# A change to a kernel

A Trainium2 kernel in raw Bass. Each change is traced through the code before it is run; then its result is given, and at the end why.

## The inputs

From the reference program:

~~~python
D_MODEL = 1024
BATCH = 1
SEQ = 512
DEPTH = 2
N_A = DEPTH // 2
N_B = DEPTH - N_A
POOL_WINDOWS = (2, 4, 8, 16)
POOL_GROUP = D_MODEL // len(POOL_WINDOWS)
N_HEADS = 16
HEAD_DIM = 64
N_KV_GROUPS = 4
HEADS_PER_GROUP = N_HEADS // N_KV_GROUPS
CMP_STRIDE = 16
CMP_LEN = 2 * CMP_STRIDE
CMP_HIDDEN = 128
SLC_BLOCK = 64
N_SELECT = 16
WINDOW = 512
Q_BLOCK = 64
N_BRANCH = 3
ROPE_THETA = 500000.0
ROT_DIM = HEAD_DIM // 4
D_FF = 2816
CONV_W = 3
PLE_DIM = 256
EPS = 1e-6
NEG = -1e30
FORCE_SCORE = 1e4
N_Q_HEADS = 8
N_KV_HEADS = 2
GROUP = N_Q_HEADS // N_KV_HEADS
WINDOW_2 = 128
ATTN_BLOCK = WINDOW_2
Q_WIDTH = N_Q_HEADS * HEAD_DIM
KV_WIDTH = N_KV_HEADS * HEAD_DIM
NUM_BUCKETS = 32
MAX_DISTANCE = 128
CONV_CHANNELS = D_MODEL // 2
CONV_WIDTH = 31
EVEN_IN = Q_WIDTH + 2 * KV_WIDTH + 2 * CONV_CHANNELS
EVEN_CAT = Q_WIDTH + CONV_CHANNELS
LRU_WIDTH = D_MODEL
LRU_HEADS = 8
LRU_BLOCK = LRU_WIDTH // LRU_HEADS
LRU_CONV_WIDTH = 4
RG_LRU_C = 8.0
RMS_EPS = 1e-6
LN_EPS = 1e-5
def setup_inputs(seed=0):
    out = dict(first_inputs(seed))
    for name, value in second_inputs(seed + 1).items():
        if name != "x":
            out[name + "_2"] = value
    return out
def setup_inputs(seed=0):
    import zlib
    import numpy as np
    out = dict(_drawn_inputs(seed))
    spreads = {}
    factors = {'norm_kv': 4.431,
     'cmp_pos_k': 8.0,
     'ffn_conv_b': 2.669,
     'norm_ple': 5.079,
     'norm_ffn1_2': 4.685,
     'norm_mix_2': 3.375,
     'norm_ffn2_2': 5.568,
     'attn_sinks_2': 27.675,
     'conv_ln_g_2': 22.066,
     'conv_ln_b_2': 22.727,
     'gate_a_b_2': 47.764,
     'gate_x_b_2': 31.503,
     'norm_final_2': 22.041,
     'conv_b_b_2': 8.0,
     'lru_conv_b_2': 4.387,
     'rel_bias_2': 3.17}
    for name, (base, spread) in spreads.items():
        noise = np.random.default_rng([zlib.crc32(name.encode()), seed]).standard_normal(out[name].shape)
        drawn = base * np.exp(spread * noise) if base else spread * noise
        out[name] = jnp.asarray(drawn.astype(out[name].dtype))
    for name, factor in factors.items():
        out[name] = (out[name] * factor).astype(out[name].dtype)
    return out
~~~

## The kernel

This version passes the check below. Parts that the changes do not touch are left out, as marked.

~~~python
from contextlib import ExitStack
import concourse.bass as bass
import numpy as np
from concourse import mybir
F32 = mybir.dt.float32
F32R = mybir.dt.float32r
BF16 = mybir.dt.bfloat16
I32 = mybir.dt.int32
ALU = mybir.AluOpType
ACT = mybir.ActivationFunctionType
AX = mybir.AxisListType.X
P = 128
T = 512
NT = T // P
D = 1024
ND = D // P
DFF = 2816
NF = DFF // P
HALF_F = NF // 2
SLOT = 16
# ... lines 21 to 25 left out
POOL_WINDOWS = (2, 4, 8, 16)
# ... lines 27 to 31 left out
TAPS = 31
PAD = 3
CC = 4
# ... lines 35 to 64 left out
J0, TILES, SEGS_BEFORE = {}, [], [0]
for _name, _jobs, _tiles, _segs in STAGES:
    J0[_name] = len(TILES)
# ... lines 68 to 73 left out
PREPS = ["up0", "ple0", "kv", "up1", "ple1", "final1", "up2", "mixe", "up3", "up4", "mixo", "up5", "final2"]
GAIN = {"up0": "ffn0", "ple0": "ple0", "kv": "kv", "up1": "ffn1", "ple1": "ple1", "up2": "ffn2", "mixe": "mixe",
        "up3": "ffn3", "up4": "ffn4", "mixo": "mixo", "up5": "ffn5"}
PREP_OF = {n: i for i, n in enumerate(PREPS)}
# ... lines 78 to 93 left out
        STAGE_ORDER.append("attn")
    if _name == "ple1":
        STAGE_ORDER.append("final1")
STAGE_ORDER.append("final2")
NEXT_PREP = {"pool": "up0", "down0": "ple0", "ple0": "kv", "wout0": "up1", "down1": "ple1", "ple1": "final1",
# ... lines 99 to 104 stand in the diff
                 ("pv", 1), ("qk", 3), ("turn", 3), ("pv", 2))
T_ORDER = (0, 2, 3, 1)
USES = ((0,), (1,), (2, 3))
SLOTS = 4
CS_BANKS = (2, 3, 4, 7)
# ... lines 110 to 120 left out
def x_before(prep):
    return ND * PREP_OF[prep]
# ... lines 123 to 132 left out
def build(nc, a, stop_after=None):
    with ExitStack() as ctx:
        def sb(name, shape, dt=F32, to=ctx):
            return to.enter_context(nc.sbuf_tensor(name, shape, dt))
        def sem(name):
            return ctx.enter_context(nc.semaphore(name))
# ... lines 139 to 145 left out
        w_raw = [sb(f"w_raw{s}", [P, SLOT * P]) for s in range(2)]
        w_hi = [sb(f"w_hi{s}", [P, SLOT * P], F32R) for s in range(2)]
        w_lo = [sb(f"w_lo{s}", [P, SLOT * P], F32R) for s in range(2)]
# ... lines 149 to 151 left out
        taps_in = sb("taps_in", [P, 2, PAD + T])
# ... lines 153 to 155 left out
        silu_g = sb("silu_g", [P, T])
        hid = sb("hid", [P, 2, T])
        ones = sb("ones", [P, P])
        ident = sb("ident", [P, P])
        eps = sb("eps", [P, 2])
# ... lines 161 to 168 stand in the diff
            act_lo = sb("act_lo", [P, NF, T], F32R, to=part)
        with ExitStack() as part:
            p_hi = sb("p_hi", [P, 2, T], F32R, to=part)
            p_lo = sb("p_lo", [P, 2, T], F32R, to=part)
            ple_t = sb("ple_t", [P, 2, T], to=part)
# ... lines 174 to 231 left out
            sp4 = sb("sp4", [P, ND], to=part)
            sp8 = sb("sp8", [P, ND], to=part)
            expv = sb("expv", [P, 4, T], to=part)
            lt = sb("lt", [P, 6, ND], to=part)
        bank = [ctx.enter_context(nc.psum_tensor(f"bank{i}", [P, T], F32)) for i in range(8)]
# ... lines 237 to 243 stand in the diff
        ident_set = sem("ident_set")
        seg_done = sem("seg_done")
        acc_free = sem("acc_free")
        x_ready = sem("x_ready")
        h_hi_done, h_lo_done = sem("h_hi_done"), sem("h_lo_done")
        sq_done, sq_added = sem("sq_done"), sem("sq_added")
        stat_done, root_done, rs_done = sem("stat_done"), sem("root_done"), sem("rs_done")
        seeded, tapped, silu_done, hid_done = sem("seeded"), sem("tapped"), sem("silu_done"), sem("hid_done")
        act_hi_done, act_lo_done = sem("act_hi_done"), sem("act_lo_done")
# ... lines 253 to 259 stand in the diff
        h2_hi_done, h2_lo_done = sem("h2_hi_done"), sem("h2_lo_done")
        kvc_done = sem("kvc_done")
        rot_done, cos_mul, sin_mul, roped = sem("rot_done"), sem("cos_mul"), sem("sin_mul"), sem("roped")
        rs_turned, rs_col_done = sem("rs_turned"), sem("rs_col_done")
# ... lines 264 to 289 left out
        def col(name, m):
            at = VC[name] + m
            return vec[:, at:at + 1] if isinstance(at, int) else vec[:, bass.ds(at, 1)]
        enabled = STAGE_ORDER if stop_after is None else STAGE_ORDER[:STAGE_ORDER.index(stop_after) + 1]
        n_jobs = max([J0[s] + JOBS_OF[s] for s in enabled if s in J0])
        def job_tiles(j):
            return TILES[j] * P
        block = ctx.enter_context(nc.Block())
        @block.sync
# ... lines 299 to 311 stand in the diff
                n = JOBS_OF[stage]
                if n < 8:
                    for q in range(n):
                        load(stage, q, q)
# ... lines 316 to 325 stand in the diff
                    sp.dma_start(taps_in[:, :, PAD:], a["p"][l]).then_inc(p_loaded, 16)
                if stage == "ple0" and "kproj" in enabled:
                    sp.wait_ge(w_lo_done, J0["ple0"] + 4)
                    for i, n in enumerate(("cmp_w1_k", "cmp_w1_v")):
                        sp.dma_start(cw1[:, i], a[n]).then_inc(aux_loaded, 16)
                    for i, n in enumerate(("cmp_w2_k", "cmp_w2_k", "cmp_w2_v")):
                        sp.dma_start(cw2[:, i], a[n]).then_inc(aux_loaded, 16)
                    for i, n in enumerate(("cmp_pos_k", "cmp_pos_v")):
                        sp.dma_start(cpos[:, i], a[n]).then_inc(aux_loaded, 16)
                    sp.dma_start(rot[:], a["consts"][:, P:2 * P]).then_inc(aux_loaded, 16)
                    sp.dma_start(mask_bf[:], a["mask_bf"]).then_inc(aux_loaded, 16)
                    sp.dma_start(cmask[:], a["cmask"]).then_inc(aux_loaded, 16)
                    sp.dma_start(pos_i[:], a["positions"].broadcast_to([P, T])).then_inc(pos_loaded, 16)
                if stage == "ein":
                    sp.wait_ge(seg_done, SEG0["ein"])
                    sp.dma_start(sinks[:], a["sinks"].broadcast_to([P, 8])).then_inc(e_loaded, 16)
                    sp.dma_start(relb[:], a["rel_bias"]).then_inc(e_loaded, 16)
                    sp.dma_start(onehot[:], a["onehot"]).then_inc(e_loaded, 16)
                    sp.dma_start(outside[:], a["outside"]).then_inc(e_loaded, 16)
                    sp.dma_start(flip[:], a["consts"][:, 2 * P:3 * P]).then_inc(e_loaded, 16)
                if stage == "einv":
                    sp.wait_ge(diag_vec, 1)
                    sp.dma_start(scratch.ap().rearrange("(h d) -> h d", h=8), diag[:]).then_inc(diag_out, 16)
                    sp.wait_ge(diag_out, 16)
                    spread = bass.AP(tensor=scratch.ap().tensor, offset=0, ap=[[1, P], [BLOCK_F + 1, 8], [1, 2 * P]])
                    sp.dma_start(ebias[:], spread).then_inc(diag_in, 16)
            if stop_after is None:
                for m in range(ND):
                    sp.wait_ge(out_ready, m + 1)
                    sp.dma_start(a["out"][m], x[:, m, :]).then_inc(stored, 16)
                sp.wait_ge(stored, 16 * ND)
            else:
                sp.wait_ge(x_ready, x_before(NEXT_PREP[stop_after]) + ND)
                sp.dma_start(a["out"].rearrange("m p t -> p m t"), x[:]).then_inc(stored, 16)
                sp.wait_ge(stored, 16)
        @block.tensor
        def _(pe):
# ... lines 363 to 366 left out
            def tile_of(slot, n):
                return w_hi[slot][:, n * P:(n + 1) * P], w_lo[slot][:, n * P:(n + 1) * P]
            def stats(prep):
                n = PREP_OF[prep]
                if n == 0:
                    pe.wait_ge(const_set, 3)
                pe.wait_ge(sq_added, 9 * (n + 1))
                pe.matmul(bank[STAT][:], ones[:], sq_sum[:], start=True, stop=True).then_inc(stat_done, 1)
            def up(n):
                stage = f"up{n}"
                def body(i):
                    for u in range(2):
                        f, slot = 2 * i + u, (J0[stage] + u) % 2
                        pe.wait_ge(w_lo_done, J0[stage] + f + 1)
                        for g in range(2):
                            pe.wait_ge(acc_free, FREE0[stage] + 2 * f + g - 3)
                            for k in range(ND):
                                if u == 0 and g == 0:
                                    pe.wait_ge(h_lo_done, H_COUNT[stage] + k + 1)
# ... lines 386 to 392 stand in the diff
                stage, nxt = f"down{n}", NEXT_PREP[f"down{n}"]
                pe.wait_ge(acc_free, FREE0[stage])
                def body(i):
                    for u in range(4):
                        m, half, slot = 2 * i + u // 2, u % 2, (J0[stage] + u) % 2
                        pe.wait_ge(w_lo_done, J0[stage] + 4 * i + u + 1)
                        if half == 0:
                            pe.wait_ge(x_ready, x_before(nxt) + m - 1)
# ... lines 401 to 405 left out
                        mm.then_inc(seg_done, 1)
                pairs(pe, ND // 2, body)
            def ple(l):
                stage = f"ple{l}"
                stats(stage)
                def body(i):
                    for u in range(2):
                        m, slot = 2 * i + u, (J0[stage] + u) % 2
                        pe.wait_ge(w_lo_done, J0[stage] + m + 1)
# ... lines 415 to 419 left out
                        mm.then_inc(seg_done, 1)
# ... lines 421 to 424 left out
                        mm.then_inc(seg_done, 1)
                pairs(pe, ND // 2, body)
            def dense(stage, q, hi, lo, ready, base, residual=None, after=None, chunks=ND, banks=4):
                j = J0[stage] + q
                pe.wait_ge(w_lo_done, j + 1)
                for g in range(2):
                    n = 2 * q + g
                    if residual is None:
                        pe.wait_ge(acc_free, FREE0[stage] + n + 1 - banks)
                    elif n >= 4:
                        pe.wait_ge(x_ready, x_before(residual) + n - 3)
                    for k in range(ND):
                        if n == 0 and k < chunks:
                            pe.wait_ge(ready, base + k + 1)
                        mm = three(bank[n % banks][:], *tile_of(j % 2, g * ND + k), hi[:, k], lo[:, k], k == 0, k == ND - 1)
                    mm.then_inc(seg_done, 1)
# ... lines 441 to 448 left out
            def turn_rs(count):
                pe.wait_ge(rs_done, count)
                for t in range(NT):
                    mm = pe.transpose(bank[MISC][:, t * P:(t + 1) * P], rs[:, t * P:(t + 1) * P], ident[:])
                mm.then_inc(rs_turned, 1)
            def pool():
                def windows(m):
                    g, out = m // 2, bank[4 + m % 4]
                    if m >= 4:
# ... lines 458 to 467 stand in the diff
                    if m >= 4:
                        pe.wait_ge(x_ready, m - 3)
                    for k in range(2):
                        if m % 2 == 0:
                            pe.wait_ge(pool_lo_done, m + k + 1)
# ... lines 473 to 483 stand in the diff
                        windows(2 * g + 4)
                        windows(2 * g + 5)
            def attention_inputs():
                def after_key(n):
                    if n == 0:
                        stats("kv")
                    if n >= 5:
                        rotate(n - 5)
                pe.wait_ge(aux_loaded, 16 * 10)
                for q in range(4):
                    dense("kproj", q, h_hi, h_lo, h_lo_done, H_COUNT["kv"], after=after_key)
                turn_rs(PREP_OF["kv"] + 1)
                for q in range(2):
                    j = J0["vproj"] + q
                    pe.wait_ge(w_lo_done, j + 1)
                    for kk in range(4):
                        k = 4 * q + kk
                        for t in range(NT):
                            if k == 0:
                                pe.wait_ge(acc_free, FREE0["vproj"] + t - 3)
                            cols = slice(t * P, (t + 1) * P)
                            w = slice(kk * T, (kk + 1) * T)
                            mm = three(bank[t][:], h_hi[:, k, cols], h_lo[:, k, cols], w_hi[j % 2][:, w],
                                       w_lo[j % 2][:, w], k == 0, k == ND - 1)
                            if k == ND - 1 or (k == 3 and t == NT - 1):
                                mm.then_inc(seg_done, 1)
# ... lines 510 to 512 left out
                pe.wait_ge(w_lo_done, j + 1)
                pe.wait_ge(h2_lo_done, ND)
                pe.wait_ge(acc_free, FREE0["gates"] - 1)
                for k in range(ND):
                    w = slice(k * 3 * NH, (k + 1) * 3 * NH)
                    mm = three(bank[2][0:3 * NH, :], w_hi[j % 2][:, w], w_lo[j % 2][:, w], h2_hi[:, k], h2_lo[:, k],
                               k == 0, k == ND - 1)
                mm.then_inc(seg_done, 1)
# ... lines 521 to 531 left out
                for t in range(NT):
                    mm = pe.transpose(bank[3][:, t * 3 * NH:(t + 1) * 3 * NH], sq[0:3 * NH, t * P:(t + 1) * P],
                                      ident[0:3 * NH, 0:3 * NH])
                mm.then_inc(seg_done, 1)
# ... lines 536 to 544 left out
                pe.matmul(bank[MISC][:, 0:NG * NC], cw2[:, 0:2].rearrange("p a d -> p (a d)"),
                          taps_in[:, 0, PAD:PAD + NG * NC], start=True, stop=True)
                for g in range(NG):
                    at = PAD + g * P
                    mm = pe.matmul(bank[MISC][:, P + g * HD:P + (g + 1) * HD], taps_in[:, 1, at:at + P], cw2[:, 2],
# ... lines 550 to 565 left out
            def attention():
                spare = 1 - J0["wout0"] % 2
                p_hi_ring, p_lo_ring = w_hi[spare], w_lo[spare]
# ... lines 569 to 607 left out
                def pv(u, x):
# ... lines 609 to 615 left out
                    for kb in USES[x]:
                        at = n % SLOTS * T + use_at(x, kb)
                        wide = slice(at, at + (NT - kb) * P)
# ... lines 619 to 654 left out
            def even():
# ... lines 656 to 661 left out
                pe.wait_ge(w_lo_done, j + 1)
# ... lines 663 to 665 left out
                mm.then_inc(seg_done, 1)
                for t in range(NT):
# ... lines 668 to 673 left out
                    mm.then_inc(seg_done, 1)
# ... lines 675 to 728 left out
            def odd():
# ... lines 730 to 745 left out
                pe.wait_ge(w_lo_done, J0["lgate"] + 1)
                pe.wait_ge(root_done, PREP_OF["mixo"] + 1)
# ... lines 748 to 782 left out
        def _(act):
            def split_w(j, count=None, segs=None):
                if j >= n_jobs:
                    return
                act.wait_ge(w_loaded[j % 2], 16 * (j // 2 + 1) if count is None else count)
                if j >= 2:
                    act.wait_ge(seg_done, SEGS_BEFORE[j - 1] if segs is None else segs)
                n = TILES[j] * P
                act.activation(w_hi[j % 2][:, 0:n], w_raw[j % 2][:, 0:n], ACT.Copy).then_inc(w_hi_done, 1)
# ... lines 792 to 795 left out
            def root(prep):
                n = PREP_OF[prep]
                act.wait_ge(stat_done, n + 1)
                act.activation(rs[:], bank[STAT][:], ACT.Sqrt, bias=eps[:, 0:1], scale=1.0 / D).then_inc(root_done, 1)
            def wait_x(prep, m):
                n = PREP_OF[prep]
                act.wait_ge(sq_added, 9 * n + m + 1)
                wait_apart(x_ready, x_before(prep) + m + 1)
            def hi_of_x(prep, m):
                act.activation(h_hi[:, m], x[:, m], ACT.Copy, scale=col(GAIN[prep], m)).then_inc(h_hi_done, 1)
            def square(prep, m):
                act.activation(sq[:], x[:, m], ACT.Square).then_inc(sq_done, 1)
            def prepare(prep, m):
                if prep in GAIN:
                    if isinstance(m, int):
                        act.wait_ge(x_ready, x_before(prep) + m + 1)
                    else:
                        wait_x(prep, m)
                    hi_of_x(prep, m)
                    if isinstance(m, int):
                        act.wait_ge(sq_added, 9 * PREP_OF[prep] + m + 1)
                else:
                    wait_x(prep, m)
                square(prep, m)
            def conv_up(l):
# ... lines 821 to 824 left out
                def body(i):
                    for u in range(2):
                        f, j = 2 * i + u, j0 + u + 2
                        if not isinstance(i, int):
# ... lines 829 to 832 left out
                        for g in (1, 0):
                            wait_apart(acc_free, FREE0[stage] + 2 * f + 2)
                            act.activation(bank[CONV_A + g][:], taps_in[:, g, PAD:], ACT.Identity,
                                           bias=col(f"conv{l}_b", g * NF + f), scale=col(f"conv{l}_2", g * NF + f))\
# ... lines 837 to 840 left out
                        act.activation(act_hi[:, f], hid[:, u], ACT.Copy).then_inc(act_hi_done, 1)
                pairs(act, NF // 2, body)
            def glu_up(n):
                stage = f"up{n}"
                n0, j0, s0 = n * NF, J0[stage], SEG0[stage]
                def body(i):
                    for u in range(2):
                        f, j = 2 * i + u, j0 + u
                        if isinstance(i, int):
# ... lines 850 to 856 left out
                        act.activation(silu_g[:], taps_in[:, u, PAD:], ACT.Silu).then_inc(silu_done, 1)
                        wait_apart(hid_done, n0 + f + 1)
                        act.activation(act_hi[:, f], hid[:, u], ACT.Copy).then_inc(act_hi_done, 1)
                pairs(act, NF // 2, body, peel=1)
            def down(n):
                stage, nxt = f"down{n}", NEXT_PREP[f"down{n}"]
                j0, s0 = J0[stage], SEG0[stage]
                def body(i):
                    for u in range(4):
                        q, j = 4 * i + u, j0 + u
                        if isinstance(i, int):
# ... lines 868 to 870 left out
                        if u % 2 == 1:
                            prepare(nxt, 2 * i + u // 2)
                pairs(act, ND // 2, body)
            def ple(l):
# ... lines 875 to 877 left out
                for k in range(2):
                    act.activation(p_hi[:, k], taps_in[:, k, PAD:], ACT.Copy).then_inc(p_hi_done, 1)
                root(stage)
                def body(i):
                    for u in range(2):
                        m, j = 2 * i + u, j0 + u
                        if isinstance(i, int):
# ... lines 885 to 890 left out
                        square(nxt, m)
                pairs(act, ND // 2, body)
                if nxt in GAIN:
                    act.wait_ge(seg_done, SEGS_BEFORE[J0[stage] + ND])
                    for m in range(ND):
# ... lines 896 to 920 stand in the diff
                root("kv")
                split_w(J0["kproj"] + 1)
                for i in range(2):
                    act.wait_ge(trig_step, 9 + 3 * i)
# ... lines 925 to 928 left out
                for t in range(NT):
                    act.wait_ge(seg_done, SEG0["vproj"] + t + 2)
                    act.activation(vst[:, t, :, :, 0:HD], bank[t][:].rearrange("p (b g d) -> p b g d", b=2, g=NG), ACT.Copy,
                                   scale=rs_col[:, t:t + 1]).then_inc(v_hi_done, 1)
# ... lines 933 to 936 left out
                act.activation(cpos_b[:], bank[STAT][:, 256:258], ACT.Copy).then_inc(cmp_act, 1)
                act.wait_ge(cmp_act, 1)
                act.wait_ge(cmp_vec, 1)
                hk = taps_in[:, 0, PAD:PAD + NG * NC].rearrange("p (g c) -> p g c", g=NG)
                act.activation(hk[:, :, 0:NCMP], bank[STAT][:, 0:NG * NCMP].rearrange("p (g c) -> p g c", g=NG),
                               ACT.Gelu_apprx_tanh, bias=cpos_b[:, 0:1]).then_inc(cmp_act, 1)
                hv = taps_in[:, 1, PAD:].rearrange("p (g r c) -> p g r c", g=NG, r=4)
                for r in range(4):
                    act.activation(hv[:, :, r, 0:NCMP],
                                   bank[STAT][:, P:P + NG * NCMP].rearrange("p (g c) -> p g c", g=NG),
                                   ACT.Gelu_apprx_tanh, bias=cpos_b[:, 1:2]).then_inc(cmp_act, 1)
                def key_his(r):
                    act.wait_ge(roped, r + 1)
                    for half in range(2):
                        src, g = slice(half * HD, (half + 1) * HD), 2 * (r % 2) + half
                        for to in (src, slice((1 - half) * HD, (2 - half) * HD)):
                            act.activation(kst[to, r // 2, g, 0], kT[src, r], ACT.Copy).then_inc(k_hi_done, 1)
                def query_his(c):
# ... lines 955 to 957 left out
                    for half in range(2):
                        rows = slice(half * HD, (half + 1) * HD)
                        act.activation(oq[rows, 2 * c + half], qr[c % 3][rows], ACT.Copy).then_inc(q_hi_done, 1)
                split_w(J0["qproj"] + 1)
                act.wait_ge(seg_done, SEG0["gates"])
# ... lines 963 to 972 left out
            def attention():
                spare = 1 - J0["wout0"] % 2
                def exps(u, i):
# ... lines 976 to 980 left out
                    act.activation(probs[u % 3][:, at:at + n], bank[t][:, 0:n], ACT.Exp, bias=st[:, 0, t:t + 1],
                                   accum_out=st[:, 1, t:t + 1]).then_inc(u_exp, 1)
                def keep_hi(u, x):
# ... lines 984 to 988 left out
                    act.activation(w_hi[spare][:, at:at + span], bank[4 + n % 2][:, 0:span], ACT.Copy).then_inc(u_hi, 1)
                def keep_half(s):
# ... lines 991 to 993 left out
                    act.activation(qr[s % 2][0:HD], bank[6 + s % 2][HD:P], ACT.Copy).then_inc(half_kept, 1)
                def out_hi(c):
                    act.wait_ge(o_sum, 2 * c + 2)
                    act.activation(o_hi[:, c], o_f[c % 2][:], ACT.Copy).then_inc(o_hi_done, 1)
# ... lines 998 to 1000 left out
                for u in range(UNITS + 6):
# ... lines 1002 to 1019 left out
                    if u == 1:
                        for t in range(NT):
                            act.wait_ge(cs_turned, t + 1)
                            act.activation(pc_hi[:, :, t * P:(t + 1) * P],
                                           bank[4 + t % 2][:].rearrange("p (g q) -> p g q", g=NG), ACT.Copy).then_inc(cs_hi, 1)
                        act.wait_ge(vc_zero, 1)
                        act.wait_ge(cmp_vec, 3)
                        for r in range(4):
# ... lines 1028 to 1030 left out
                            act.activation(to, src, ACT.Copy).then_inc(vc_hi_done, 1)
            def residual(stage):
                nxt = NEXT_PREP[stage]
                for q in range(4):
                    split_w(J0[stage] + q + 1)
                    for g in range(2):
                        prepare(nxt, 2 * q + g)
            def even():
                for c in range(6):
# ... lines 1040 to 1042 left out
                    if c < 4:
                        act.wait_ge(acc_free, FREE0["ein"] + 2 * c + 2)
                        act.activation(taps_in[:, c % 2, PAD:], taps_in[:, c % 2, PAD:], ACT.Sigmoid).then_inc(glu_sig, 1)
                        act.wait_ge(glu_done, c + 1)
                        act.activation(cy[:, c], glu[:, c, TAPS - 1:], ACT.Identity, bias=col("cb_b", c),
                                       scale=col("cb_w", (TAPS - 1) * CC + c)).then_inc(y_seed, 1)
                split_w(J0["wout1"])
                def exps(u):
# ... lines 1051 to 1057 left out
                    act.activation(st[:, 0], st[:, 1], ACT.Exp, bias=sinks[:, u:u + 1]).then_inc(exp_done, 1)
                def keep(u, t):
# ... lines 1060 to 1064 left out
                    act.activation(hid[:, t % 2, cols], bank[4 + t % 2][:, cols], ACT.Copy).then_inc(kept_a, 1)
                for u in range(E_UNITS + 3):
# ... lines 1067 to 1073 left out
                    if u >= 4 and u % 2 == 0:
                        r = (u - 4) // 2
                        act.wait_ge(pv_done, 8 * (r + 1))
                        act.activation(e_hi[:, r], bank[6][:], ACT.Copy).then_inc(o_hi_done, 1)
# ... lines 1078 to 1082 left out
                    if u == LN_AT[0] + 1:
                        for c in range(CC):
# ... lines 1085 to 1087 left out
                            act.activation(sq[:], cy[:, c], ACT.Square).then_inc(ln_sq, 1)
                    if u == LN_AT[1] + 2:
# ... lines 1090 to 1093 left out
                        for c in range(CC):
                            act.wait_ge(ln_act, 2 + c)
                            act.activation(e_hi[:, CC + c], cy[:, c], ACT.Copy).then_inc(ln_hi, 1)
            def odd():
                act.wait_ge(lam_vec, 1)
                act.activation(lt[:, 1], lt[:, 0], ACT.Exp, scale=-1.0).then_inc(lam_act, 1)
                for q in range(4):
# ... lines 1101 to 1103 left out
                    for g in range(2):
                        c = 2 * q + g
                        act.wait_ge(acc_free, FREE0["rec"] + c + 1)
                        act.activation(rc[:, c], taps_in[:, g, PAD:], ACT.Identity, bias=col("lru_b", c),
                                       scale=col("lru_w", 3 * ND + c)).then_inc(r_seed, 1)
                        act.wait_ge(r_tap, 3 * c + 3)
                        act.activation(r_hi[:, c], rc[:, c], ACT.Copy).then_inc(rc_hi, 1)
                split_w(J0["ogate"])
                for c in range(ND):
                    for g, (to, bias) in enumerate(((ra, "ga_b"), (ri, "gx_b"))):
                        act.wait_ge(lgate_done, 2 * c + g + 1)
                        act.activation(to[:, c], bank[4 + (2 * c + g) % 4][:], ACT.Sigmoid, bias=col(bias, c))\
# ... lines 1116 to 1119 left out
                def factors(hh):
                    for k in range(4):
# ... lines 1122 to 1124 left out
                        act.activation(expv[:, k], ra[:, c], ACT.Exp, scale=sp8[:, c:c + 1]).then_inc(lru_act, 1)
                    for k in range(4):
                        c = 4 * hh + k
                        act.wait_ge(lru_act, 12 * hh + k + 1)
                        act.activation(ra[:, c], ra[:, c], ACT.Tanh, scale=sp4[:, c:c + 1]).then_inc(lru_act, 1)
                    for k in range(4):
# ... lines 1131 to 1133 left out
                        act.activation(rc[:, c], ra[:, c], ACT.Sqrt).then_inc(lru_act, 1)
                def gate_chunk(c):
                    act.wait_ge(acc_free, FREE0["ogate"] + c + 1)
                    act.activation(taps_in[:, c % 2, PAD:], taps_in[:, c % 2, PAD:], ACT.Gelu_apprx_tanh)\
                        .then_inc(gel_done, 1)
                    act.wait_ge(y_done, c + 1)
                    act.activation(r_hi[:, c], hid[:, c % 2], ACT.Copy).then_inc(y_hi, 1)
# ... lines 1141 to 1147 left out
            for stage in enabled:
# ... lines 1149 to 1151 left out
                elif stage in ("up0", "up1"):
# ... lines 1153 to 1163 left out
                elif stage == "final1":
                    root("final1")
                    for m in range(ND):
                        prepare("up2", m)
                elif stage == "final2":
                    root("final2")
                elif stage in ("wout0", "wout1", "wout2"):
                    residual(stage)
# ... lines 1172 to 1176 left out
        def _(dve):
            def split_w(j, count=None):
                if j >= n_jobs:
                    return
                dve.wait_ge(w_hi_done, j + 1 if count is None else count)
                n = TILES[j] * P
                dve.tensor_tensor(w_lo[j % 2][:, 0:n], w_raw[j % 2][:, 0:n], w_hi[j % 2][:, 0:n].bitcast(F32),
                                  ALU.subtract).then_inc(w_lo_done, 1)
            def norm_factors(prep):
                n = PREP_OF[prep]
                dve.wait_ge(root_done, n + 1)
                dve.reciprocal(rs[:], rs[:]).then_inc(rs_done, 1)
                dve.wait_ge(rs_done, n + 1)
            def split_x(prep, m):
                dve.wait_ge(h_hi_done, H_COUNT[prep] + m + 1)
                dve.scalar_tensor_tensor(out=h_lo[:, m], in0=x[:, m], scalar=col(GAIN[prep], m),
                                         in1=h_hi[:, m].bitcast(F32), op0=ALU.mult, op1=ALU.subtract).then_inc(h_lo_done, 1)
            def add_to_x(prep, m, acc, factor):
                dve.scalar_tensor_tensor(out=x[:, m], in0=acc, scalar=factor, in1=x[:, m], op0=ALU.mult,
                                         op1=ALU.add).then_inc(x_ready, 1)
                dve.wait_ge(x_ready, x_before(prep) + m + 1)
            def start():
# ... lines 1199 to 1225 stand in the diff
                split_w(j0 + 1)
                norm_factors(stage)
                def body(i):
                    for u in range(2):
                        f = 2 * i + u
                        for g in range(2):
                            dve.wait_ge(seg_done, s0 + 2 * f + g + 1)
                            dve.tensor_tensor(taps_in[:, g, PAD:], bank[2 * u + g][:], rs[:], ALU.mult).then_inc(acc_free, 1)
                        if not isinstance(i, int) or f < NF - 1:
                            split_w(j0 + u + 2 if not isinstance(i, int) else j0 + f + 2, j0 + f + 3)
                        for n, (tap, g) in enumerate(((1, 1), (1, 0), (0, 1), (0, 0))):
# ... lines 1237 to 1241 left out
                            dve.scalar_tensor_tensor(out=acc, in0=taps_in[:, g, PAD - back:PAD - back + T],
# ... lines 1243 to 1250 left out
            def glu_up(n):
                stage = f"up{n}"
                n0, j0, s0 = n * NF, J0[stage], SEG0[stage]
                def body(i):
                    for u in range(2):
                        f = 2 * i + u
                        split_w(j0 + u + 1 if not isinstance(i, int) else j0 + f + 1, j0 + f + 2)
                        if isinstance(i, int) and f == 0:
                            norm_factors(stage)
                        dve.wait_ge(seg_done, s0 + 2 * f + 1)
                        dve.tensor_tensor(taps_in[:, u, PAD:], bank[2 * u][:], rs[:], ALU.mult).then_inc(acc_free, 1)
                        dve.wait_ge(seg_done, s0 + 2 * f + 2)
# ... lines 1263 to 1268 left out
            def down(n):
# ... lines 1270 to 1272 left out
                def body(i):
                    for u in range(4):
                        q = 4 * i + u
                        split_w(j0 + u + 1 if not isinstance(i, int) else j0 + q + 1, j0 + q + 2)
                        if u % 2 == 1:
                            m = 2 * i + u // 2
                            dve.wait_ge(seg_done, s0 + q + 1)
                            add_to_x(nxt, m, bank[u // 2][:], factor)
                            if nxt in GAIN:
                                split_x(nxt, m)
                pairs(dve, ND // 2, body)
            def ple(l):
                stage, nxt = f"ple{l}", NEXT_PREP[f"ple{l}"]
                j0, s0 = J0[stage], SEG0[stage]
                for k in range(2):
                    dve.wait_ge(p_hi_done, 2 * l + k + 1)
                    dve.tensor_tensor(p_lo[:, k], taps_in[:, k, PAD:], p_hi[:, k].bitcast(F32), ALU.subtract)\
                        .then_inc(p_lo_done, 1)
                norm_factors(stage)
                def body(i):
                    for u in range(2):
                        m = 2 * i + u
                        split_w(j0 + u + 1 if not isinstance(i, int) else j0 + m + 1, j0 + m + 2)
                        dve.wait_ge(seg_done, s0 + 2 * m + 1)
                        dve.tensor_tensor(ple_t[:, u], bank[2 * u][:], rs[:], ALU.mult).then_inc(acc_free, 1)
                        dve.wait_ge(seg_done, s0 + 2 * m + 2)
# ... lines 1299 to 1303 left out
                if nxt in GAIN:
                    for m in range(ND):
                        split_x(nxt, m)
# ... lines 1307 to 1334 left out
            def attention_inputs():
                norm_factors("kv")
                dve.memset(taps_in[:, :, PAD:], 0.0).then_inc(cmp_vec, 1)
# ... lines 1338 to 1366 left out
                for q in range(4):
                    for n in (2 * q, 2 * q + 1):
                        dve.wait_ge(seg_done, SEG0["kproj"] + n + 1)
# ... lines 1370 to 1389 left out
                for t in range(NT):
                    dve.wait_ge(seg_done, SEG0["vproj"] + t + 2)
                    dve.wait_ge(v_hi_done, t + 1)
                    dve.scalar_tensor_tensor(out=vst[:, t, :, :, HD:P], in0=bank[t][:].rearrange("p (b g d) -> p b g d", b=2, g=NG),
                                             scalar=rs_col[:, t:t + 1], in1=vst[:, t, :, :, 0:HD].bitcast(F32),
                                             op0=ALU.mult, op1=ALU.subtract).then_inc(acc_free, 1)
                dve.wait_ge(seg_done, SEG0["gates"] + 1)
                dve.tensor_copy(sq[0:3 * NH], bank[2][0:3 * NH]).then_inc(acc_free, 1)
                split_w(J0["qproj"])
                dve.wait_ge(seg_done, SEG0["gates"] + 2)
# ... lines 1400 to 1408 left out
                def query_los(c):
                    for half in range(2):
                        rows, to = slice(half * HD, (half + 1) * HD), slice((1 - half) * HD, (2 - half) * HD)
                        dve.wait_ge(q_hi_done, 2 * c + half + 1)
                        dve.tensor_tensor(oq[to, 2 * c + half], qr[c % 3][rows], oq[rows, 2 * c + half].bitcast(F32),
                                          ALU.subtract).then_inc(q_lo_done, 1)
# ... lines 1415 to 1421 left out
                for n in range(2 * 4):
                    if n % 2 == 0 and n:
                        split_w(J0["qproj"] + n // 2 + 1)
                    dve.wait_ge(seg_done, SEG0["qproj"] + n + 1)
# ... lines 1426 to 1437 left out
            def attention():
# ... lines 1439 to 1473 left out
                for u in range(UNITS + 4):
# ... lines 1475 to 1492 left out
                    if u == 1:
                        for t in range(NT):
                            dve.wait_ge(cs_hi, t + 1)
                            cols = slice(t * P, (t + 1) * P)
                            dve.tensor_tensor(pc_lo[:, :, cols], bank[4 + t % 2][:].rearrange("p (g q) -> p g q", g=NG),
                                              pc_hi[:, :, cols].bitcast(F32), ALU.subtract).then_inc(cs_lo, 1)
                        for r in range(4):
# ... lines 1500 to 1503 left out
                            dve.tensor_tensor(to, src, hi.bitcast(F32), ALU.subtract).then_inc(vc_lo_done, 1)
# ... lines 1505 to 1512 left out
            def inverse(u):
# ... lines 1514 to 1517 left out
                dve.reciprocal(st[:, 2], st[:, 1]).then_inc(u_rec, 1)
            def keep_lo(u, x):
# ... lines 1520 to 1522 left out
                dve.tensor_tensor(w_lo[spare][:, at:at + span], bank[4 + n % 2][:, 0:span],
                                  w_hi[spare][:, at:at + span].bitcast(F32), ALU.subtract).then_inc(u_lo, 1)
# ... lines 1525 to 1531 left out
            def residual(stage):
                nxt = NEXT_PREP[stage]
                for q in range(4):
                    split_w(J0[stage] + q + 1)
                    for m in (2 * q, 2 * q + 1):
                        dve.wait_ge(seg_done, SEG0[stage] + m + 1)
                        add_to_x(nxt, m, bank[m % 4][:], 1.0)
                        split_x(nxt, m)
# ... lines 1540 to 1545 left out
            def even():
# ... lines 1547 to 1562 left out
                for q in range(6):
# ... lines 1564 to 1566 left out
                    for n in (2 * q, 2 * q + 1):
                        dve.wait_ge(seg_done, SEG0["ein"] + n + 1)
# ... lines 1569 to 1579 left out
                dve.wait_ge(seg_done, SEG0["einv"] + 1)
# ... lines 1581 to 1585 left out
                for t in range(NT):
                    dve.wait_ge(seg_done, SEG0["einv"] + t + 2)
# ... lines 1588 to 1596 left out
                def bias(u, t):
# ... lines 1598 to 1620 left out
                def scale(u, t):
# ... lines 1622 to 1892 left out
    half = HD // 8
# ... lines 1894 to 2025 left out
~~~

## The check

Each version is built for the chip and then run in the instruction-level simulator with its race detector on. The run must end, and the outputs must be finite and agree with the reference within bounds. A version can fail by a data race, a semaphore race, a deadlock, NaN or inf, wrong values, a read of memory that it has not written, or a refusal by the build. The simulator fills memory that was never written with NaN and refuses most reads of bytes that still belong to an earlier tile.

## Change 1, to the kernel above

~~~diff
--- before.py
+++ after.py
@@ -99,6 +99,7 @@
              "final1": "up2", "down2": "mixe", "wout1": "up3", "down3": "up4", "down4": "mixo", "wout2": "up5",
              "down5": "final2"}
 BAND = P + CS
+HALF_POOL = SLOT * P // 2
 ROPE_FREE = [FREE0["kproj"] + 5 + _r for _r in range(4)] + [None] + [FREE0["qproj"] + 1 + _r for _r in range(8)]
 CS_SHIFTED, CS_DONE = NT + 2 * 2 + 1, NT + 2 * 7 + 1
 UNIT_ORDER_PE = (("qk", 0), ("turn", 0), ("qk", 1), ("pv", 3), ("turn", 1), ("qk", 2), ("pv", 0), ("turn", 2),
@@ -161,8 +162,10 @@
         with ExitStack() as part:
             x_tok = sb("x_tok", [P, NT, D], to=part)
             band = sb("band", [P, 2, len(POOL_WINDOWS), BAND], to=part)
+            band_rs = sb("band_rs", [P, NT, len(POOL_WINDOWS), BAND], to=part)
             x_sq = sb("x_sq", [P, 2, D], to=part)
             t_sum = sb("t_sum", [P, 3, NT], to=part)
+            warm = sb("warm", [P, 1], to=part)
             pool_tap = sb("pool_tap", [P, 1], to=part)
         with ExitStack() as part:
             act_hi = sb("act_hi", [P, NF, T], F32R, to=part)
@@ -237,7 +240,7 @@
         STAT, CONV_A, CONV_G, MISC, LN = 4, 5, 6, 7, 7
         o_hi, o_lo = (oq[:].rearrange("p (c k) t -> p k c t", k=2)[:, k] for k in range(2))
         scratch = nc.dram_tensor("diag_scratch", [8 * (BLOCK_F + 1)], F32, kind="Internal")
-        x_loaded, vec_loaded = sem("x_loaded"), sem("vec_loaded")
+        x_loaded, vec_loaded = [sem("x_loaded0"), sem("x_loaded1")], sem("vec_loaded")
         w_loaded = [sem("w_loaded0"), sem("w_loaded1")]
         w_hi_done, w_lo_done = sem("w_hi_done"), sem("w_lo_done")
         const_set = sem("const_set")
@@ -253,7 +256,9 @@
         p_loaded, p_hi_done, p_lo_done = sem("p_loaded"), sem("p_hi_done"), sem("p_lo_done")
         sig_done, prod_done = sem("sig_done"), sem("prod_done")
         tok_loaded = [sem(f"tok_loaded{t}") for t in range(NT)]
-        tok_sum, tok_root, tok_inv, tok_done = sem("tok_sum"), sem("tok_root"), sem("tok_inv"), sem("tok_done")
+        tok_sum_a, tok_sum_v, tok_root, tok_inv = sem("tok_sum_a"), sem("tok_sum_v"), sem("tok_root"), sem("tok_inv")
+        band_v, band_a, warmed = sem("band_v"), sem("band_a"), sem("warmed")
+        band_loaded, half_hi_done, half_lo_done = sem("band_loaded"), sem("half_hi_done"), sem("half_lo_done")
         pool_u_done, pool_hi_done, pool_lo_done = sem("pool_u_done"), sem("pool_hi_done"), sem("pool_lo_done")
         aux_loaded, pos_loaded = sem("aux_loaded"), sem("pos_loaded")
         trig_step, sin_done = sem("trig_step"), sem("sin_done")
@@ -299,13 +304,13 @@
         def _(sp):
             for t in range(NT):
                 sp.dma_start(x_tok[:, t], a["x_tok"][t]).then_inc(tok_loaded[t], 16)
-            sp.dma_start(band[:], a["band"]).then_inc(vec_loaded, 16)
+            sp.dma_start(band[:], a["band"]).then_inc(band_loaded, 16)
+            sp.dma_start(w_raw[0][:, 0:SLOT * P], a["w_pool"][0]).then_inc(w_loaded[0], 16)
             sp.dma_start(vec[:], a["vec"]).then_inc(vec_loaded, 16)
-            sp.dma_start(ident[:], a["consts"][:, 0:P]).then_inc(vec_loaded, 16)
             def load(stage, q, u):
                 j = J0[stage] + u
                 n = TILES[j] * P
-                if j >= 1:
+                if j >= 2:
                     sp.wait_ge(w_lo_done, J0[stage] + q - 1)
                 sp.dma_start(w_raw[j % 2][:, 0:n], a["w_" + stage][q]).then_inc(w_loaded[j % 2], 16)
             def load_all(stage):
@@ -316,10 +321,13 @@
                 else:
                     pairs(sp, n // 2, lambda i: [load(stage, 2 * i + u, u) for u in range(2)])
             for stage in enabled:
-                if stage in J0:
+                if stage == "pool":
+                    for half in range(2):
+                        chunks = slice(half * ND // 2, (half + 1) * ND // 2)
+                        sp.dma_start(x[:, chunks], a["x"][:, chunks]).then_inc(x_loaded[half], 16)
+                    sp.dma_start(ident[:], a["consts"][:, 0:P]).then_inc(vec_loaded, 16)
+                elif stage in J0:
                     load_all(stage)
-                if stage == "pool":
-                    sp.dma_start(x[:], a["x"]).then_inc(x_loaded, 16)
                 if stage in ("down0", "down1"):
                     l = int(stage[-1])
                     sp.wait_ge(hid_done, NF * (l + 1))
@@ -386,7 +394,7 @@
                                 mm = three(bank[2 * u + g][:], *tile_of(slot, g * ND + k), h_hi[:, k], h_lo[:, k],
                                            k == 0, k == ND - 1)
                             mm.then_inc(seg_done, 1)
-                            if isinstance(i, int) and 2 * f + g == 0:
+                            if isinstance(i, int) and 2 * f + g == (1 if n == 0 else 0):
                                 stats(stage)
                 pairs(pe, NF // 2, body, peel=1)
             def down(n):
@@ -458,10 +466,13 @@
                         pe.wait_ge(pool_lo_done, m - 3)
                     for t in range(NT):
                         if m == 0:
-                            pe.wait_ge(tok_done, t + 1)
+                            if t < NT - 1:
+                                pe.wait_ge(band_v, t + 1)
+                            else:
+                                pe.wait_ge(band_a, 1)
                         wide = min(BAND, T - t * P)
                         mm = pe.matmul(out[:, t * P:t * P + wide], x_tok[:, t, m * P:(m + 1) * P],
-                                       band[:, min(t, 1), g, 0:wide], start=t == 0, stop=t == NT - 1,
+                                       band_rs[:, t, g, 0:wide], start=t == 0, stop=t == NT - 1,
                                        skip_group_check=True)
                     mm.then_inc(pool_u_done, 1)
                 def mix(m):
@@ -473,11 +484,15 @@
                         mm = three(bank[m % 4][:], *tile_of(0, 2 * m + k), h_hi[:, m // 2 * 2 + k],
                                    h_lo[:, m // 2 * 2 + k], k == 0, k == 1)
                     mm.then_inc(seg_done, 1)
-                pe.wait_ge(vec_loaded, 48)
+                for t in range(NT):
+                    pe.wait_ge(tok_loaded[t], 16)
                 for m in range(4):
                     windows(m)
-                pe.wait_ge(w_lo_done, 1)
                 for g in range(len(POOL_WINDOWS)):
+                    if g == 0:
+                        pe.wait_ge(half_lo_done, 1)
+                    if g == 2:
+                        pe.wait_ge(w_lo_done, 1)
                     mix(2 * g)
                     mix(2 * g + 1)
                     if g < 2:
@@ -896,25 +911,43 @@
                         hi_of_x(nxt, m)
             def start():
                 act.wait_ge(const_set, 3)
-                for t in range(NT):
+                act.activation(warm[:], eps[:, 0:1], ACT.Square).then_inc(warmed, 1)
+                for t in (0, 2):
                     act.wait_ge(tok_loaded[t], 16)
-                    if t >= 2:
-                        act.wait_ge(tok_sum, t - 1)
-                    act.activation(x_sq[:, t % 2], x_tok[:, t], ACT.Square, accum_out=t_sum[:, 0, t:t + 1]).then_inc(tok_sum, 1)
-                for t in range(NT):
-                    act.wait_ge(tok_sum, t + 1)
-                    act.activation(t_sum[:, 1, t:t + 1], t_sum[:, 0, t:t + 1], ACT.Sqrt, bias=eps[:, 0:1], scale=1.0 / D)\
-                        .then_inc(tok_root, 1)
-                split_w(0)
+                    act.activation(x_sq[:, 0], x_tok[:, t], ACT.Square, accum_out=t_sum[:, 0, t:t + 1]).then_inc(tok_sum_a, 1)
+                    act.wait_ge(tok_sum_a, t // 2 + 1)
+                act.wait_ge(tok_sum_v, 2)
+                act.activation(t_sum[:, 1], t_sum[:, 0], ACT.Sqrt, bias=eps[:, 0:1], scale=1.0 / D).then_inc(tok_root, 1)
+                act.wait_ge(tok_inv, 1)
+                act.wait_ge(band_loaded, 16)
+                act.activation(band_rs[:, 3], band[:, 1], ACT.Copy, scale=t_sum[:, 2, 3:4]).then_inc(band_a, 1)
+                act.wait_ge(w_loaded[0], 16)
+                act.activation(w_hi[0][:, 0:HALF_POOL], w_raw[0][:, 0:HALF_POOL], ACT.Copy).then_inc(half_hi_done, 1)
             def pool():
-                act.wait_ge(vec_loaded, 48)
-                for m in range(ND):
+                def average_hi(m):
                     act.wait_ge(pool_u_done, m + 1)
                     act.activation(h_hi[:, m], bank[4 + m % 4][:], ACT.Copy, scale=col("mix0", m)).then_inc(pool_hi_done, 1)
+                def residual_hi(m):
+                    act.wait_ge(seg_done, m // 2 * 2 + 2)
+                    act.wait_ge(x_ready, x_before("up0") + m + 1)
+                    hi_of_x("up0", m)
+                act.wait_ge(vec_loaded, 16)
+                average_hi(0)
+                average_hi(1)
+                act.activation(w_hi[0][:, HALF_POOL:], w_raw[0][:, HALF_POOL:], ACT.Copy).then_inc(w_hi_done, 1)
+                for m in range(2, 6):
+                    average_hi(m)
                 split_w(1)
-                act.wait_ge(seg_done, ND)
+                average_hi(6)
+                average_hi(7)
                 for m in range(ND):
-                    prepare("up0", m)
+                    residual_hi(m)
+                    if m >= 2:
+                        act.wait_ge(sq_added, 9 * PREP_OF["up0"] + m - 1)
+                        square("up0", m - 2)
+                for m in (ND - 2, ND - 1):
+                    act.wait_ge(sq_added, 9 * PREP_OF["up0"] + m + 1)
+                    square("up0", m)
             def attention_inputs():
                 for m in range(ND):
                     act.activation(h2_hi[:, m], x[:, m], ACT.Copy, scale=col("mix1", m)).then_inc(h2_hi_done, 1)
@@ -1199,27 +1232,56 @@
                 dve.memset(ones[:], 1.0).then_inc(const_set, 1)
                 dve.memset(eps[:, 0:1], EPS).then_inc(const_set, 1)
                 dve.memset(eps[:, 1:2], LN_EPS).then_inc(const_set, 1)
-                dve.memset(taps_in[:], 0.0).then_inc(acc_free, 4)
-                for t in range(NT):
-                    dve.wait_ge(tok_root, t + 1)
-                    dve.reciprocal(t_sum[:, 2, t:t + 1], t_sum[:, 1, t:t + 1]).then_inc(tok_inv, 1)
-                    dve.wait_ge(tok_inv, t + 1)
-                    dve.tensor_scalar(x_tok[:, t], x_tok[:, t], t_sum[:, 2, t:t + 1], None, ALU.mult).then_inc(tok_done, 1)
-                split_w(0)
+                for n, t in enumerate((1, 3)):
+                    dve.wait_ge(tok_loaded[t], 16)
+                    if n:
+                        dve.wait_ge(tok_sum_v, n)
+                    dve.scalar_tensor_tensor(out=x_sq[:, 1], in0=x_tok[:, t], scalar=1.0, in1=x_tok[:, t], op0=ALU.mult,
+                                             op1=ALU.mult, accum_out=t_sum[:, 0, t:t + 1]).then_inc(tok_sum_v, 1)
+                dve.wait_ge(tok_root, 1)
+                dve.reciprocal(t_sum[:, 2], t_sum[:, 1]).then_inc(tok_inv, 1)
+                dve.wait_ge(tok_inv, 1)
+                dve.wait_ge(band_loaded, 16)
+                for t in range(NT - 1):
+                    dve.tensor_scalar(band_rs[:, t], band[:, min(t, 1)], t_sum[:, 2, t:t + 1], None, ALU.mult).then_inc(band_v, 1)
+                dve.wait_ge(half_hi_done, 1)
+                dve.tensor_tensor(w_lo[0][:, 0:HALF_POOL], w_raw[0][:, 0:HALF_POOL], w_hi[0][:, 0:HALF_POOL].bitcast(F32),
+                                  ALU.subtract).then_inc(half_lo_done, 1)
             def pool():
-                dve.wait_ge(vec_loaded, 48)
-                for m in range(ND):
+                def average_lo(m):
                     dve.wait_ge(pool_hi_done, m + 1)
                     dve.scalar_tensor_tensor(out=h_lo[:, m], in0=bank[4 + m % 4][:], scalar=col("mix0", m),
                                              in1=h_hi[:, m].bitcast(F32), op0=ALU.mult, op1=ALU.subtract)\
                         .then_inc(pool_lo_done, 1)
-                dve.wait_ge(x_loaded, 16)
-                split_w(1)
-                for m in range(ND):
+                def residual(m):
+                    dve.wait_ge(x_loaded[m // (ND // 2)], 16)
                     dve.wait_ge(seg_done, m + 1)
                     add_to_x("up0", m, bank[m % 4][:], col("pool_scale", m))
-                for m in range(ND):
-                    split_x("up0", m)
+                dve.wait_ge(vec_loaded, 16)
+                average_lo(0)
+                average_lo(1)
+                dve.wait_ge(w_hi_done, 1)
+                dve.tensor_tensor(w_lo[0][:, HALF_POOL:], w_raw[0][:, HALF_POOL:], w_hi[0][:, HALF_POOL:].bitcast(F32),
+                                  ALU.subtract).then_inc(w_lo_done, 1)
+                average_lo(2)
+                average_lo(3)
+                dve.memset(taps_in[:], 0.0).then_inc(acc_free, 4)
+                for m in range(2):
+                    residual(m)
+                average_lo(4)
+                average_lo(5)
+                split_w(1)
+                for m in (2, 3):
+                    residual(m)
+                average_lo(6)
+                average_lo(7)
+                split_x("up0", 0)
+                split_x("up0", 1)
+                for m in range(4, ND):
+                    residual(m)
+                    split_x("up0", m - 2)
+                split_x("up0", 6)
+                split_x("up0", 7)
             def conv_up(l):
                 stage = f"up{l}"
                 n0, j0, s0 = l * NF, J0[stage], SEG0[stage]
~~~

### Trace

1. The hunks in order.
- HALF_POOL = 16*128//2 = 1024 columns.
- New SBUF tensors: band_rs [128,4,4,BAND] and warm [128,1], both in the `part` scope of x_tok.
- x_loaded becomes two semaphores. tok_sum and tok_done are replaced by tok_sum_a, tok_sum_v, band_v, band_a, warmed, band_loaded, half_hi_done and half_lo_done.
- SP: band goes to band_loaded, w_pool to w_loaded[0], vec to vec_loaded. The load guard becomes j >= 2. x comes in two halves, and ident goes last, on vec_loaded.
- PE: stats for up0 comes after segment 1. windows reads band_rs. The vec_loaded 48 wait is replaced by token waits, and the weight wait is split by half.
- ACT: start and pool are rewritten, with squares delayed.
- DVE: start and pool are rewritten. The taps_in memset (acc_free +4) moves into pool, and split_x is interleaved with the residuals on banks 0-3.

2. Space. x_tok takes 16384 bytes, x_sq 8192, and band_rs 4*4*BAND*4, in a `part` scope that closes before act_hi and act_lo open. Those two take 2*22*512*4 = 90112 bytes. Growth of some 9 KB in the smaller scope sets no new maximum.

3. Token statistics. ACT squares t=0, waits `tok_sum_a` 1, squares t=2, waits 2. DVE does t=1, waits `tok_sum_v` 1, then t=3. ACT waits `tok_sum_v` 2, so all four columns of t_sum[:,0] are written before the Sqrt. The reciprocal waits tok_root 1, and both scalers wait tok_inv 1. No cycle appears: ACT needs tok_sum_v before its root, and DVE supplies it without needing ACT. Every operand is in SBUF and starts at partition 0, so there is no quadrant mismatch.

4. band_rs. DVE writes t = 0..2 from band[:, min(t,1)] and increments band_v to 3. ACT writes t=3 from band[:,1] with scale t_sum[:,2,3:4]. Both wait band_loaded 16, which a single DMA raises. At m=0 PE waits band_v 1, 2, 3 and band_a 1 before the matching matmul. x_tok is no longer rewritten and is waited for through tok_loaded. These reads are ordered.

5. Pool weights. w_loaded[0] gets 16 from one DMA. ACT makes columns 0:1024, then DVE makes the low half and raises half_lo_done. mix(m) uses tiles 2m and 2m+1, so m = 0..3 use tiles 0..7, exactly the first half. g=2 waits w_lo_done 1, raised by the second half. Job 1 loads w_raw[1] with no earlier user. Job 2 waits w_lo_done >= 1, so w_raw[0] is released only after both splits. That holds.

6. Does PE wait for average_lo before mixing? mix(0) waits pool_lo_done 1 and 2, which DVE gives before its second-half split. mix(4) and mix(5) wait x_ready 1 and 2, from residual(0) and residual(1), which need seg_done 1 and 2 and x_loaded[0]. windows(4) and windows(5) come after mix(1) and feed average 4 and 5. ACT takes averages 0..5 before split_w(1), then 6 and 7. No closed loop is found.

7. vec_loaded. SP issues, with no wait between them:
`sp.dma_start(vec[:], a["vec"]).then_inc(vec_loaded, 16)`
then the two x halves, then
`sp.dma_start(ident[:], a["consts"][:, 0:P]).then_inc(vec_loaded, 16)`.
Both ACT and DVE run `wait_ge(vec_loaded, 16)` before reading col("mix0", m). The semaphore can total 32. Is 16 proof that vec landed? In "DMA: Bandwidth & Descriptors" the Trainium skill says that two DMAs in flight on one semaphore can fill each other's count, and that completion is not FIFO per issuing engine. No step of SP waits for anything an engine does after its vec wait before ident is issued: no wait stands in the pool branch or before it. So increments of ident can meet the wait while part of vec is still stale. The earlier code waited for the full 48, which no mixture could meet early. The x halves received separate semaphores here; vec and ident did not. This is a semaphore race on every build, because no order exists.

8. Ident afterwards. PE formerly waited vec_loaded 48 and so covered ident. That wait is gone, and no printed line waits for 32. turn_rs reads ident behind rs_done only. A wait through ident_set may sit in the left-out lines, so this stays open.

9. acc_free. The memset raises it to 4 after average_lo(3). In up0, PE waits FREE0 + 2f + g - 3. conv_up's ACT waits FREE0 + 2f + 2 after two DVE increments per f, which implies FREE0["up0"] = 4, so the first threshold is 1. The memset alone meets it.

10. Banks 0-3 at the seam of pool and up0. Does PE wait for residual(4) before overwriting bank 0? In DVE order the lines are average_lo(7), split_x 0, split_x 1, then residual(4), which reads bank[0] after seg_done 5. PE after mix(7) has waited only x_ready 4. Up0's first matmul writes bank[0] after w_lo_done 2 (split_w(1), earlier on DVE), acc_free 1 and h_lo_done 1, which split_x("up0", 0) gives. None of these follows residual(4). The first matmul into bank 0, with start set, can therefore run before or during DVE's read of mix(4)'s result there. The old code finished all eight residuals before any split_x. This is a second fault: a PSUM data race.

11. Remaining places. residual_hi(m) waits seg_done m//2*2+2, so both mixes reading h_hi[m] are over; m=7 needs 8. square(m-2) waits sq_added m-1, which one square per DVE addition satisfies. split_x(m) rewrites h_lo[m] behind h_hi_done, which is itself behind seg_done. The up0 stats follow segment 1 and precede any later need of rs; bank 4 was last read by average_lo(4), complete by then.

12. Weighing. Two orderings are missing. The shared vec_loaded count is met at the opening of pool by both ACT and DVE, before any mixing. The bank 0 overlap comes at pool's end. The first to be met should be the vec_loaded wait that ident's increments can satisfy, so a semaphore race is forecast, with the data race on bank 0 as the runner-up.

Verdict before the run: it fails with a semaphore race (chance of passing: 4 in 100).

### Result

The version failed with a semaphore race.

~~~text
SemaphoreRace: Activation (I-9071) waits for semaphore $102 vec_loaded >= 16, which can be met by SP (I-58) (incremented it to 16) and also by SP (I-61) (incremented it to 32): on hardware the wait may pass after either.
~~~

## Trying a fix

Step 7 found it: SP I-58 is the vec load reaching 16, I-61 the ident load reaching 32, and Activation I-9071 waits for 16 on #102. Ident needs its own semaphore and waits. Step 10's bank overlap and the loosened `j >= 2` guard, which exempts dynamic up0 loads, are mended too.

~~~diff
--- before.py
+++ after.py
@@ -246,4 +246,5 @@
         const_set = sem("const_set")
         ident_set = sem("ident_set")
+        ident_loaded = sem("ident_loaded")
         seg_done = sem("seg_done")
         acc_free = sem("acc_free")
@@ -311,5 +312,5 @@
                 j = J0[stage] + u
                 n = TILES[j] * P
-                if j >= 2:
+                if j >= 1:
                     sp.wait_ge(w_lo_done, J0[stage] + q - 1)
                 sp.dma_start(w_raw[j % 2][:, 0:n], a["w_" + stage][q]).then_inc(w_loaded[j % 2], 16)
@@ -326,5 +327,5 @@
                         chunks = slice(half * ND // 2, (half + 1) * ND // 2)
                         sp.dma_start(x[:, chunks], a["x"][:, chunks]).then_inc(x_loaded[half], 16)
-                    sp.dma_start(ident[:], a["consts"][:, 0:P]).then_inc(vec_loaded, 16)
+                    sp.dma_start(ident[:], a["consts"][:, 0:P]).then_inc(ident_loaded, 16)
                 elif stage in J0:
                     load_all(stage)
@@ -389,4 +390,6 @@
                         for g in range(2):
                             pe.wait_ge(acc_free, FREE0[stage] + 2 * f + g - 3)
+                            if n == 0 and isinstance(i, int) and i == 0:
+                                pe.wait_ge(x_ready, x_before(stage) + 2 * u + g + 5)
                             for k in range(ND):
                                 if u == 0 and g == 0:
@@ -499,4 +502,5 @@
                         windows(2 * g + 4)
                         windows(2 * g + 5)
+                pe.wait_ge(ident_loaded, 16)
             def attention_inputs():
                 def after_key(n):
@@ -949,4 +953,5 @@
                     act.wait_ge(sq_added, 9 * PREP_OF["up0"] + m + 1)
                     square("up0", m)
+                act.wait_ge(ident_loaded, 16)
             def attention_inputs():
                 for m in range(ND):
@@ -1283,4 +1288,5 @@
                 split_x("up0", 6)
                 split_x("up0", 7)
+                dve.wait_ge(ident_loaded, 16)
             def conv_up(l):
                 stage = f"up{l}"
~~~

With one load left on vec_loaded, 16 means vec has landed; PE, ACT and DVE each wait for ident at the end of pool. The x_ready counts 5 to 8 hold up0's first four segments until residuals 4 to 7 have read banks 0 to 3, and no residual depends on up0, so no cycle arises. `j >= 1` restores the wait for every pass of up0's loads, with threshold 0 at q=0. Left-out waits and one more semaphore remain the risk. Chance of passing: 85 in 100.

The patched version passed the check.

The pass bears out the forecast, though the patched version was not run on a chip. The patch cures the fault. `x_ready` 6 to 8 add nothing: segment 0 already waits for all eight `h_lo_done`, and `split_x("up0", 7)` follows every residual. Count 5 is the one that closes the bank 0 race of step 10: the first matmul of segment 0 waits only for `h_lo_done` 1, and `split_x("up0", 0)` stands before residual 4. No printed ACT or DVE line reads `ident`, so no printed line needs those two waits. No hunk was tested alone.

## Why change 1 failed

Among DMAs that share a semaphore, an increment that a wait does not count is safe only when it is ordered after the wait or after the increments that the wait counted; `ident`'s was neither. The Trainium skill's DMA page gives the reason: two DMAs in flight on one semaphore can fill each other's count. Before the change the 48 was the full total of three DMAs, which no subset can reach. A chip could be harmed: `col("mix0", m)` could be read before all of `vec` has landed. The run showed no stale values.

The trace in hindsight. The forecast was right; step 7 decided it. Steps 5 and 11 hold a false claim. Step 5 clears the load guard: "Job 1 loads w_raw[1] with no earlier user" and "That holds". `load(stage, 2 * i + u, u)` gives j = J0 + u, so with J0 = 1, likely from the left-out stage table, every even q of up0 has j = 1 and skips the wait under `j >= 2`. At q = 2 the needed `w_lo_done` 2 is not waited for; q = 1 waited only for 1. That data race, which no run showed, was missed; the patched version restores `j >= 1`. Step 10's bank 0 race is real by the code; no run showed it, and the patched version closes it with the wait for `x_ready` 5. Step 8's doubt rested on left-out lines; the patched version adds waits for `ident`. Step 2's 9 KB assumed an unprinted CS. Step 11 gives the additions of the squares to DVE, but no line of DVE's `pool` makes one or raises `sq_added`; they stand in left-out lines.

To carry over. When a full-total wait on a semaphore shared by several DMAs is lowered, check that every DMA still raising it is counted in full, or ordered after the wait or after the increments that the wait counts. When a load guard tests a job index, compute that index for later loop trips as well as the first.
